# A change to a kernel

A Trainium2 kernel in raw Bass. Each change is traced through the code before it is run; then its result is given, and at the end why.

## The inputs

From the reference program:

~~~python
D_MODEL = 1024
BATCH = 1
SEQ = 256
DEPTH = 2
N_MIXERS = 2
N_HEADS = 8
HEAD_DIM = D_MODEL // N_HEADS
ATTN_WIDTH = N_HEADS * HEAD_DIM
BLOCK = 256
TOPK_BLOCKS = 3
QUERY_CHUNK = 32
CONV_WIDTH = 3
D_FF = int(math.ceil((8 * D_MODEL / 3) / 256) * 256)
N_ATTN_LAYERS = (DEPTH + 1) // 2
N_CONV_LAYERS = DEPTH // 2
EPS = 1e-6
N_A_LAYERS = DEPTH // 2
N_B_LAYERS = DEPTH - N_A_LAYERS
MIX_W = D_MODEL
MEM_LEN = 256
MEM_HEADS = 4
MEM_HEAD_DIM = 64
MEM_W = MEM_HEADS * MEM_HEAD_DIM
SEQ_MIX_W = MIX_W - MEM_W
HGRN_EXPAND = 128
HGRN_HEADS = SEQ_MIX_W // HGRN_EXPAND
HGRN_DK = HGRN_EXPAND
HGRN_DV = SEQ_MIX_W // HGRN_HEADS
HGRN_CHUNK = 64
SB_HEAD_DIM = 64
SB_HEADS = SEQ_MIX_W // SB_HEAD_DIM
SB_BLOCK = 128
A_IN_W = 4 * SEQ_MIX_W + MEM_W
B_IN_W = SEQ_MIX_W + MEM_W
N_GROUPS = 4
EXPERTS_PER_GROUP = 4
N_EXPERTS = N_GROUPS * EXPERTS_PER_GROUP
TOP_K_IN_GROUP = 2
D_EXPERT = 256
DEEPNORM_ALPHA = (2 * DEPTH) ** 0.25
DEEPNORM_BETA = (8 * DEPTH) ** -0.25
def setup_inputs(seed=0):
    out = dict(first_inputs(seed))
    for name, value in second_inputs(seed + 1).items():
        if name != "x":
            out[name + "_2"] = value
    return out
def setup_inputs(seed=0):
    import zlib
    import numpy as np
    out = dict(_drawn_inputs(seed))
    spreads = {}
    factors = {'norm_mix': 3.464,
     'norm_ffn': 4.515,
     'q_gain': 8.0,
     'k_gain': 8.0,
     'mem_2': 3.461,
     'a_gnorm_2': 8.0,
     'w_mem_kv_2': 2.999,
     'b_group_2': 8.0,
     'b_router_2': 8.0}
    for name, (base, spread) in spreads.items():
        noise = np.random.default_rng([zlib.crc32(name.encode()), seed]).standard_normal(out[name].shape)
        drawn = base * np.exp(spread * noise) if base else spread * noise
        out[name] = __import__('jax').numpy.asarray(drawn.astype(out[name].dtype))
    for name, factor in factors.items():
        out[name] = (out[name] * factor).astype(out[name].dtype)
    return out
~~~

## The kernel

This version passes the check below. Parts that the changes do not touch are left out, as marked.

~~~python
import math
from contextlib import ExitStack, contextmanager
import concourse.bass as bass
from concourse import mybir
F32 = mybir.dt.float32
F32R = mybir.dt.float32r
U8 = mybir.dt.uint8
I32 = mybir.dt.int32
ALU = mybir.AluOpType
ACT = mybir.ActivationFunctionType
AX = mybir.AxisListType
P = 128
S = 256
TT = S // P
D = 1024
KT = D // P
NC = 512
UK = 4
RAW = 6
SPL = 3
# ... lines 21 to 26 left out
GRP = 4
# ... lines 28 to 31 left out
EPS = 1e-6
LN_EPS = 1e-5
ALPHA = (2 * DEPTH) ** 0.25
class Count:
    def __init__(self, sem):
        self.sem, self.n, self.per, self.it = sem, 0, 0, None
    def value(self, ahead=0):
        return self.n + ahead if self.it is None else self.it * self.per + (self.n + ahead)
    def up(self, by=1):
        self.n += by
        return self.value()
# ... lines 43 to 68 left out
PLAN = stream_plan()
C_C, C_NMIX, C_NFFN, C_CONV, C_QG, C_KG, C_GN, C_BADA, C_LN = 0, 8, 24, 40, 64, 65, 66, 72, 168
NCOL = 232
def build(nc, A, out):
    ctx = ExitStack()
    with ctx:
# ... lines 75 to 79 left out
        wh = [sb(f"w_high{i}", [P, UK, NC], F32R) for i in range(SPL)]
        wl = [sb(f"w_low{i}", [P, UK, NC], F32R) for i in range(SPL)]
        xs = sb("x_rows", [P, TT, D])
        hh = sb("h_high", [P, KT, S], F32R)
        hl = sb("h_low", [P, KT, S], F32R)
# ... lines 85 to 88 left out
        tv = sb("rows", [P, TT, D])
        rows_at = nc.sbuf_base - TT * D * 4
        rows_hi = nc.alloc_sbuf_tensor_at("rows_high_part", [P, KT, S], F32R, offset=rows_at)
        W = sb("scratch", [P, 41 * 256])
# ... lines 93 to 95 left out
        Z = sb("small", [P, 8 * 256])
        ah = sb("act_high", [P, 2, S], F32R)
        al = sb("act_low", [P, 2, S], F32R)
        ident = sb("ident", [P, P])
# ... lines 100 to 107 left out
        st = sb("stats", [P, 65])
# ... lines 109 to 115 left out
        gb = W[:, 32 * 256:40 * 256].rearrange("p (g n) -> p g n", g=2)
# ... lines 117 to 141 left out
        ps = ctx.enter_context(nc.psum_tensor("ps", [P, 8, 512], F32))
# ... lines 143 to 156 left out
        unit_used = sem("unit_used")
        act_step = sem("act_step")
        dve_step = sem("dve_step")
# ... lines 160 to 164 left out
        root_ready = sem("root_ready")
        stat_ready = sem("stat_ready")
        x0_ready = sem("x0_ready")
        row0_ready = sem("row0_ready")
        xn_ready = sem("xn_ready")
        xt_ready = sem("xt_ready")
        v_ready = sem("v_ready")
        hh_ready = sem("hh_ready")
        h_ready = sem("h_ready")
# ... lines 174 to 178 left out
        x_ready = sem("x_ready")
# ... lines 180 to 238 left out
        first_halves = [cring[:, 0, :, :], cring[:, 1, :, :],
                        W[:, 16 * 256:24 * 256].rearrange("p (k n) -> p k n", k=UK),
                        W[:, 24 * 256:32 * 256].rearrange("p (k n) -> p k n", k=UK),
                        Z[:, :].rearrange("p (k n) -> p k n", k=UK),
                        FT[:, 8:16, :].rearrange("p (k a) t -> p k (a t)", k=UK),
                        cring[:, 0, :, :], cring[:, 1, :, :]]
        levels_in = FT[:, 16:20, :].rearrange("p a t -> p (a t)")
        def layer0_acc(c):
            return accw[:, c - 4 if c < 6 else c - 2, :]
        def mod(which):
            return modA[:, 8 * which:8 * which + 8], modB[:, 8 * which:8 * which + 8]
        def ln_cols(kind, layer):
            o = C_LN + 32 * kind + 8 * layer
            return cols[:, o:o + 8], cols[:, o + 16:o + 24]
        def two_rows(x):
            return x.rearrange("p (a c) -> p a c", a=2)
        spare = FT[:, 16:20, :].rearrange("p k t -> p (k t)")
        def moba_wave(w):
            heads = []
            for h in (2 * w, 2 * w + 1):
                q, k, v = FT[:, h, :], FT[:, 8 + h, :], tv[:, :, h * P:(h + 1) * P]
# ... lines 260 to 262 left out
            return dict(heads=heads, w=3 * P, spans=((0, P), (P, 3 * P)), turns=((0, 0), (P, P), (2 * P, 2 * P)),
                        blk=2 * w, nb=2, rows=P, turned=[two_rows(x) for x in (W[:, 20 * 256:24 * 256], W[:, 16 * 256:20 * 256], spare, W[:, 20 * 256:24 * 256])],
                        prob=[two_rows(spare), tv[:, :, NC:2 * NC], two_rows(Z[:, 0:1024]), two_rows(Z[:, 1024:2048])][w])
# ... lines 266 to 329 left out
        def _(sp):
# ... lines 331 to 466 left out
            xrd = Count(x_ready)
# ... lines 468 to 473 left out
        def _(pool):
# ... lines 475 to 493 left out
            xrd = Count(x_ready)
# ... lines 495 to 544 left out
        def _(act):
# ... lines 546 to 550 left out
            def split(j=0, waited=False):
                u = n[0] + j
                if u >= LIMIT:
                    return
                w = widths.get(u, NC)
                loaded = 32 * (u // RAW + 1)
                act.wait_ge(raw_loaded[u % RAW], loaded if hsp.it is None else hsp.it * 32 + loaded)
                if u >= SPL and not waited:
                    act.wait_ge(unit_used, used.up())
                act.activation(wh[u % SPL][:, :, 0:w], raw[u % RAW][:, :, 0:w], ACT.Copy).then_inc(h_split, 1)
                hsp.up()
            def ahead(upto):
                while n[0] < upto + SPL:
                    split()
                    n[0] += 1
            xt, v, hhr = Count(xt_ready), Count(v_ready), Count(hh_ready)
            rtr, xrd, x0r = Count(root_ready), Count(x_ready), Count(x0_ready)
            evac = Count(lin_evac)
            eps_col = {EPS: st[:, 60:61], LN_EPS: st[:, 61:62]}
            stat = Count(stat_ready)
            def root_of(src, width, eps):
                act.activation(st[:, 2:4], src, ACT.Sqrt, bias=eps_col[eps], scale=1.0 / width).then_inc(root_ready, 1)
                act.wait_ge(root_ready, rtr.up())
            def root_table():
                act.activation(st[:, 63:64], st[:, 60:61], ACT.Sqrt).then_inc(act_step, 1)
                act.wait_ge(act_step, step.up())
            sc0 = Count(scaled0)
            def ln_stats():
                root_table()
                act.wait_ge(stat_ready, stat.up())
                act.activation(st[:, 2:3], st[:, 57:58], ACT.Sqrt, bias=eps_col[LN_EPS]).then_inc(root_ready, 1)
                act.wait_ge(root_ready, rtr.up())
            def ln_rest(scale0=True):
                if scale0:
                    act.wait_ge(stat_ready, stat.up())
                    act.activation(xs[:, 0, :], xs[:, 0, :], ACT.Identity, bias=st[:, 6:7], scale=st[:, 4:5]).then_inc(scaled0, 1)
                    act.wait_ge(scaled0, sc0.up())
                act.wait_ge(stat_ready, stat.up())
                act.activation(st[:, 3:4], st[:, 59:60], ACT.Sqrt, bias=eps_col[LN_EPS]).then_inc(root_ready, 1)
                act.wait_ge(root_ready, rtr.up())
            def rms_stats(first=False):
                root_table()
                for t in range(TT):
                    if not first:
                        act.wait_ge(x_ready if t else x0_ready, (xrd if t else x0r).up())
# ... lines 596 to 616 stand in the diff
                    act.activation(hh[:, 2 * g:2 * g + 2, :], bank_k(g), ACT.Copy).then_inc(hh_ready, 1)
                    hhr.up()
            act.wait_ge(cols_loaded, 16)
            scr = Count(sc_ready)
            act.activation(scol[:, :], cols[:, C_C:C_C + 8], ACT.Exp, scale=-1.0).then_inc(sc_ready, 1)
# ... lines 622 to 624 left out
            rms_stats(True)
# ... lines 626 to 631 left out
            def chunk_ready(ph, c):
                ahead(PLAN[ph] + 2 * c + 1)
                act.wait_ge(unit_used, PLAN[ph] + 2 * c + 2)
            sqs, rsr, nrm = Count(sq_sum), Count(rs_ready), Count(normed)
            sq, rs = Z[:, 0:1024], Z[:, 1024:2048]
            def qk_rs():
# ... lines 638 to 640 left out
                act.activation(rs, ps[:, 4:6, :].rearrange("p a b -> p (a b)"), ACT.Ln, bias=eps_col[EPS], scale=1.0 / P).then_inc(act_step, 1)
                act.wait_ge(act_step, step.up())
                act.activation(rs, rs, ACT.Exp, scale=-0.5).then_inc(rs_ready, 1)
# ... lines 644 to 647 left out
            def head_out(src, dst):
                act.wait_ge(o_ready, orr.up())
                act.activation(dst, src, ACT.Copy).then_inc(oh_ready, 1)
                act.wait_ge(oh_ready, ohr.up())
            def exps(waves, banks, w):
                act.wait_ge(nmax_ready, nmx.up())
                for a in range(2):
                    for t, (c0, c1) in enumerate(waves[w]["spans"]):
                        c = 4 * (w % 2) + 2 * a + t
                        i = act.activation(waves[w]["prob"][:, a, c0:c1], score_banks(w, banks)[:, a, c0:c1], ACT.Exp,
                                           bias=st[:, 8 + c:9 + c], accum_out=st[:, 16 + c:17 + c])
# ... lines 659 to 661 left out
                        else:
                            i.then_inc(act_step, 1)
                            act.wait_ge(act_step, step.up())
            def qk_out(c):
                b = 4 * (0, 2, 1, 3)[c]
                act.wait_ge(unit_used, PLAN["qkv"] + 2 * c + 2)
                act.activation(FT[:, b:b + 4, :].rearrange("p k t -> p (k t)"),
                               pair().rearrange("p a b -> p (a b)"), ACT.Copy).then_inc(act_step, 1)
                act.wait_ge(act_step, step.up())
                act.activation(sq, pair().rearrange("p a b -> p (a b)"), ACT.Square).then_inc(lin_evac, 1)
                act.wait_ge(lin_evac, evac.up())
                lin[0] += 1
            def values_out(c):
                act.activation(tv[:, :, c * NC:(c + 1) * NC], pair(), ACT.Copy).then_inc(lin_evac, 1)
# ... lines 676 to 700 left out
            act.wait_ge(unit_used, PLAN["qkv"] + 10)
# ... lines 702 to 708 left out
            head_out(moba_out(0), ah[:, :, :])
            act.wait_ge(unit_used, PLAN["qkv"] + 12)
            head_out(moba_out(1), hh[:, 2:4, :])
            values_out(1)
            ahead(PLAN["wo0"])
            head_out(moba_out(2), hh[:, 4:6, :])
            head_out(moba_out(3), hh[:, 6:8, :])
            def mem_turn_out(l, w):
                act.wait_ge(pt_ready, ptr.up())
# ... lines 718 to 727 stand in the diff
            silr, atr, ahr = Count(sil_ready), Count(at_ready), Count(ah_ready)
            mtn = Count(mem_turned)
            def mem_part(g):
                act.wait_ge(mem_turned, mtn.up())
                act.activation(mem_h[:, 2 * g:2 * g + 2, :], ps[:, 3, :].rearrange("p (k t) -> p k t", k=2), ACT.Copy).then_inc(mem_high, 1)
            def ffn(ph, chunks, with_mem=False):
                def silu():
                    act.wait_ge(unit_used, used.up())
                    act.activation(Z[:, 0:512].rearrange("p (t n) -> p t n", t=2), ps[:, 0:2, 0:FW], ACT.Silu).then_inc(sil_ready, 1)
                    silr.up()
                def high():
                    act.wait_ge(at_ready, atr.up())
                    act.activation(ah[:, :, :], ps[:, 2, :].rearrange("p (k t) -> p k t", k=2), ACT.Copy).then_inc(ah_ready, 1)
                    ahr.up()
                def chunk(j, last=False):
# ... lines 743 to 752 left out
                split(1, True)
# ... lines 754 to 762 left out
                    chunk(0)
                    chunk(3)
                n[0] += 6 * loops
                for r in reversed(range(chunks - 1 - peeled - 2 * loops)):
# ... lines 767 to 776 stand in the diff
                hhr.up()
            for c in range(6):
                if c == 5:
                    ahead(PLAN["win"] + 10)
                    act.wait_ge(unit_used, PLAN["win"] + 11)
# ... lines 782 to 786 left out
                else:
                    i = act.activation(Z[:, 0:1024] if c % 2 == 0 else Z[:, 1024:2048],
# ... lines 789 to 800 left out
            act.wait_ge(x_ready, xrd.up())
            for l in range(DEPTH):
# ... lines 803 to 805 left out
                act.activation(mk[:, l, :, :].rearrange("p b m -> p (b m)"), pair(0, 1).rearrange("p a b -> p (a b)"), ACT.Copy).then_inc(act_step, 1)
                act.wait_ge(act_step, step.up())
# ... lines 808 to 811 left out
            def features(b0, nb, func, last=True, skip=0, scale=1.0):
                src = pair().rearrange("p a (b t) -> p (a b) t", t=S)[:, skip:skip + nb, :]
                act.activation(FT[:, b0:b0 + nb, :], src, func, scale=scale).then_inc(lin_evac if last else act_step, 1)
                act.wait_ge(lin_evac if last else act_step, (evac if last else step).up())
            def rows(c0, w):
                act.activation(tv[:, :, c0:c0 + w], pair()[:, :, 0:w], ACT.Copy).then_inc(lin_evac, 1)
# ... lines 818 to 820 left out
            def done(c):
                act.wait_ge(unit_used, PLAN["a_in"] + 2 * c + 2)
# ... lines 823 to 910 left out
            def root_logs(a):
                act.wait_ge(sq_sum, sqs.up())
                act.activation(two_heads(kd, a), ps[:, a, :].rearrange("p (b t) -> p b t", t=S), ACT.Ln, bias=eps_col[EPS],
                               scale=1.0 / P).then_inc(act_step, 1)
# ... lines 915 to 944 left out
            def moe(ph, scale, shift):
# ... lines 946 to 972 left out
                def high():
                    act.wait_ge(at_ready, atr.up())
                    act.activation(ah[:, :, 0:P], ps[:, 1, 0:S].rearrange("p (k s) -> p k s", k=2), ACT.Copy).then_inc(ah_ready, 1)
                    ahr.up()
# ... lines 977 to 1117 left out
        def _(dve):
# ... lines 1119 to 1123 left out
            def split(j=0):
                u = n[0] + j
                if u >= LIMIT:
                    return
                w = widths.get(u, NC)
                dve.wait_ge(h_split, hsp.up())
                dve.tensor_tensor(wl[u % SPL][:, :, 0:w], raw[u % RAW][:, :, 0:w],
                                             wh[u % SPL][:, :, 0:w].bitcast(F32), ALU.subtract).then_inc(l_split, 1)
                lsp.up()
            def ahead(upto):
                while n[0] < upto + SPL:
                    split()
                    n[0] += 1
            rtr, xrd, x0r = Count(root_ready), Count(x_ready), Count(x0_ready)
            xn, xt, v, hhr, hr = Count(xn_ready), Count(xt_ready), Count(v_ready), Count(hh_ready), Count(h_ready)
# ... lines 1139 to 1152 left out
            dve.tensor_scalar(st[:, 62:63], cols[:, C_QG:C_QG + 1], P ** -0.5, None, ALU.mult).then_inc(dve_step, 1)
            dve.wait_ge(dve_step, step.up())
            dve.wait_ge(sc_ready, 1)
            dve.tensor_scalar(scol[:, :], scol[:, :], 1.0, None, ALU.add).then_inc(dve_step, 1)
            dve.wait_ge(dve_step, step.up())
            dve.reciprocal(scol[:, :], scol[:, :]).then_inc(dve_step, 1)
            dve.wait_ge(dve_step, step.up())
            dve.tensor_tensor(scol[:, :], scol[:, :], cols[:, C_C:C_C + 8], ALU.mult).then_inc(dve_step, 1)
# ... lines 1161 to 1179 left out
            def mod_cols(layer, which, bank):
                dve.wait_ge(mod_sums, msum.up())
                m = ps[:, bank, 0:16]
                b = cols[:, C_BADA + 48 * layer + 24 * which:C_BADA + 48 * layer + 24 * which + 16]
                gain = cols[:, (C_NFFN if which else C_NMIX) + 8 * layer:(C_NFFN if which else C_NMIX) + 8 * layer + 8]
                o = slice(8 * which, 8 * which + 8)
                dve.tensor_tensor(modB[:, o], m[:, 0:8], b[:, 0:8], ALU.add).then_inc(dve_step, 1)
                dve.wait_ge(dve_step, step.up())
                dve.tensor_tensor(modA[:, o], m[:, 8:16], b[:, 8:16], ALU.add).then_inc(dve_step, 1)
                dve.wait_ge(dve_step, step.up())
                dve.scalar_tensor_tensor(modA[:, o], modA[:, o], 1.0, gain, ALU.add, ALU.mult).then_inc(mod_taken, 1)
                dve.wait_ge(mod_taken, mtk.up())
            def mod_gate(g, bank):
                dve.wait_ge(mod_sums, msum.up())
                dve.tensor_tensor(gb[:, g, :], ps[:, bank:bank + 2, :].rearrange("p a b -> p (a b)"), gb[:, g, :], ALU.add).then_inc(mod_taken, 1)
                dve.wait_ge(mod_taken, mtk.up())
            def rms_apply():
                dve.wait_ge(root_ready, rtr.up())
                dve.reciprocal(st[:, 4:6], st[:, 2:4]).then_inc(dve_step, 1)
                dve.wait_ge(dve_step, step.up())
                dve.tensor_scalar(tv[:, 0, :], xs[:, 0, :], st[:, 4:5], None, ALU.mult).then_inc(dve_step, 1)
# ... lines 1201 to 1206 stand in the diff
                dve.wait_ge(hh_ready, hhr.up())
                dve.tensor_tensor(hl[:, 2 * g:2 * g + 2, :], bank_k(g),
# ... lines 1209 to 1224 stand in the diff
                    low(g)
                xt.n += 4
            def first_ada(h):
                acc = acc_of(0, h // 2)
                dve.wait_ge(ada_first[h % 6], 32 if h >= 6 else 16)
                for k in range(UK):
                    w, s = first_halves[h][:, k, :], scol[:, UK * (h % 2) + k:UK * (h % 2) + k + 1]
                    if k == 0 and h in (0, 2, 4, 6):
                        i = dve.tensor_scalar(acc, w, s, None, ALU.mult)
                    else:
                        i = dve.scalar_tensor_tensor(acc, w, s, acc, ALU.mult, ALU.add)
# ... lines 1236 to 1247 left out
            def qk_norm(c):
# ... lines 1249 to 1252 left out
                dve.scalar_tensor_tensor(f, f, gain, Z[:, 1024:2048], ALU.mult, ALU.mult).then_inc(normed, 1)
                dve.wait_ge(normed, nrm.up())
            r0r = Count(row0_ready)
            sr, nmx = Count(s_ready), Count(nmax_ready)
            er, pr, ohr, olr = Count(e_ready), Count(p_ready), Count(oh_ready), Count(ol_ready)
            def head_low(src, h, dst):
                dve.wait_ge(oh_ready, ohr.up())
                dve.tensor_tensor(dst, src, h.bitcast(F32), ALU.subtract).then_inc(ol_ready, 1)
                dve.wait_ge(ol_ready, olr.up())
            def maxima(waves, banks, w):
# ... lines 1263 to 1265 left out
                for t, (c0, c1) in enumerate(m["spans"]):
                    dve.tensor_reduce(
                        st[:, 8 + 4 * b + t:12 + 4 * b:2], s[:, :, c0:c1], AX.X, ALU.max, negate=True).then_inc(nmax_ready if t else dve_step, 1)
# ... lines 1269 to 1320 left out
            head_low(moba_out(0), ah[:, :, :], al[:, :, :])
            ada(0, 8, acc_of(0, 8), parts=(1,))
            head_low(moba_out(1), hh[:, 2:4, :], hl[:, 2:4, :])
            ahead(PLAN["wo0"])
            head_low(moba_out(2), hh[:, 4:6, :], hl[:, 4:6, :])
            head_low(moba_out(3), hh[:, 6:8, :], hl[:, 6:8, :])
            ada(0, 9, acc_of(0, 9))
# ... lines 1328 to 1349 stand in the diff
            def mem_rest(g):
                dve.wait_ge(mem_high, mhi.up())
                dve.tensor_tensor(mem_l[:, 2 * g:2 * g + 2, :], ps[:, 3, :].rearrange("p (k t) -> p k t", k=2),
                                  mem_h[:, 2 * g:2 * g + 2, :].bitcast(F32), ALU.subtract).then_inc(mem_low, 1)
            def ffn(ph, chunks, weight, extra=None, first_extra=None, tail=None):
                def product(c, r=0):
                    dve.wait_ge(sil_ready, silr.up())
                    for t in range(TT):
                        sil = Z[:, t * FW:(t + 1) * FW]
                        up = ps[:, t, FW:2 * FW]
                        dve.scalar_tensor_tensor(
                            Z[:, 512 + t * FW:512 + (t + 1) * FW], sil, weight(t, c), up, ALU.mult, ALU.mult).then_inc(act_ready, 1)
                        acr.up()
                def low_part():
                    dve.wait_ge(ah_ready, ahr.up())
                    dve.tensor_tensor(al[:, :, :], ps[:, 2, :].rearrange("p (k t) -> p k t", k=2),
                                                 ah[:, :, :].bitcast(F32), ALU.subtract).then_inc(a_split, 1)
# ... lines 1367 to 1395 left out
                        chunk(it * 2 + (r + 1 + 2 * peeled), 3 * r, extra and (lambda: extra(r, it)))
                n[0] += 6 * (loops - peeled)
                rest = chunks - 1 - 2 * loops
                for q in range(rest):
# ... lines 1400 to 1413 stand in the diff
            cu = FT[:, 0:8, :]
            cy = FT[:, 8:16, :]
            def gated_low(g):
                dve.wait_ge(hh_ready, hhr.up())
                dve.tensor_tensor(hl[:, 4 * g:4 * g + 4, :], Z[:, 1024 * g:1024 * g + 1024].rearrange("p (k t) -> p k t", k=4),
                                            hh[:, 4 * g:4 * g + 4, :].bitcast(F32), ALU.subtract).then_inc(h_ready, 1)
                hr.up()
            for c in range(6):
# ... lines 1422 to 1433 left out
                if c in (2, 3):
                    f = cu[:, 4 * (c - 2):4 * (c - 1), :].rearrange("p k t -> p (k t)")
                    dve.tensor_tensor(f, f, Z[:, 1024 * (c % 2):1024 * (c % 2) + 1024], ALU.mult).then_inc(lin_taken, 1)
                    dve.wait_ge(lin_taken, ptk.up())
                    for k in range(4 * (c - 2), 4 * (c - 1)):
                        w = lambda j: cols[:, C_CONV + 8 * j + k:C_CONV + 8 * j + k + 1]
                        dve.tensor_scalar(cy[:, k, :], cu[:, k, :], w(2), None, ALU.mult).then_inc(dve_step, 1)
                        dve.wait_ge(dve_step, step.up())
                        dve.scalar_tensor_tensor(cy[:, k, 1:S], cu[:, k, 0:S - 1], w(1), cy[:, k, 1:S], ALU.mult, ALU.add).then_inc(dve_step, 1)
                        dve.wait_ge(dve_step, step.up())
                        dve.scalar_tensor_tensor(cy[:, k, 2:S], cu[:, k, 0:S - 2], w(0), cy[:, k, 2:S], ALU.mult, ALU.add).then_inc(dve_step, 1)
                        dve.wait_ge(dve_step, step.up())
                if c >= 4:
                    z = Z[:, 1024 * (c % 2):1024 * (c % 2) + 1024]
                    dve.tensor_tensor(z, z, cy[:, 4 * (c - 4):4 * (c - 3), :].rearrange("p k t -> p (k t)"), ALU.mult).then_inc(lin_taken, 1)
                    dve.wait_ge(lin_taken, ptk.up())
            gated_low(1)
# ... lines 1451 to 1457 stand in the diff
            add_gated(1, "mem")
            ahead(PLAN["mem"] + 1)
            transposed_plain()
            ahead(PLAN["mem"] + 3)
# ... lines 1462 to 1473 left out
            dve.scalar_tensor_tensor(kd, f, -1.0, f, ALU.mult, ALU.min).then_inc(qk_in, 1)
# ... lines 1475 to 1477 left out
            dve.scalar_tensor_tensor(pfx, f, 0.0, kd, ALU.min, ALU.subtract).then_inc(dve_step, 1)
            dve.wait_ge(dve_step, step.up())
            dve.scalar_tensor_tensor(sfx, f, 0.0, kd, ALU.max, ALU.add).then_inc(qk_in, 1)
            dve.wait_ge(qk_in, dkr.up())
            ahead(PLAN["a_in"] + 5)
            for m in (1, 2, 4, 8, 16, 32):
                pairs = block_decay(m).rearrange("p h (b c) -> p h b c", c=2)
                dve.tensor_tensor(block_decay(2 * m), pairs[:, :, :, 0], pairs[:, :, :, 1],
                                  ALU.add).then_inc(sums_ready if m == 32 else dve_step, 1)
# ... lines 1487 to 1490 left out
            dve.tensor_tensor(qd, q, pfx, ALU.mult).then_inc(dk_ready, 1)
# ... lines 1492 to 1815 left out
        def _(pe):
            lsp, used = Count(l_split), Count(unit_used)
            n = [0]
            def mm3(o, h1, l1, h2, l2, start, stop):
                pe.matmul(o, h1, h2, start=start, stop=False, skip_group_check=True)
                pe.matmul(o, h1, l2, start=False, stop=False, skip_group_check=True)
                return pe.matmul(o, l1, h2, start=False, stop=stop, skip_group_check=True)
            def unit_rows(u, bank, k0, w, first, last, rows0=False, fresh=()):
                pe.wait_ge(l_split, lsp.up())
                for t in range(TT):
                    for k in range(UK):
                        tok = slice(t * P, (t + 1) * P)
# ... lines 1828 to 1832 left out
                    if rows0 and t == 0:
                        i.then_inc(row0_ready, 1)
                        r0r.up()
                i.then_inc(unit_used, 1)
                used.up()
            def bank_of_h(fresh, k):
                if fresh and k % 2 == 0:
                    pe.wait_ge(h_ready, hr.up())
# ... lines 1841 to 1850 left out
            evac, r0r = Count(lin_evac), Count(row0_ready)
            lin = [0]
            def chunk(kind, w=NC, fresh=False, between=None):
# ... lines 1854 to 1856 left out
                for q in range(2):
                    if kind == "rows":
                        unit_rows(n[0], lambda t: ps[:, pair + t, :], UK * q, w, q == 0, q == 1)
                    else:
                        pe.wait_ge(l_split, lsp.up())
                        unit_features(n[0], pair, w // P, UK * q, q == 0, q == 1, fresh).then_inc(unit_used, 1)
                        used.up()
                    n[0] += 1
                    if between and q == 0:
                        between()
                lin[0] += 1
            hr, xrd = Count(h_ready), Count(x_ready)
            olr = Count(ol_ready)
            def out_rows(fresh=False, begun=False):
                for c in range(2):
                    for q in range(1 if begun and c == 0 else 0, 2):
                        unit_rows(n[0], lambda t: ps[:, 4 + 2 * t + c, :], UK * q, NC, q == 0, q == 1, c == q == 1,
                                  ((0,) if q else (0, 2)) if fresh and c == 0 else ())
                        n[0] += 1
            xn, xt = Count(xn_ready), Count(xt_ready)
            def transposes(src):
                for g in range(4):
                    for k in range(2):
                        for t in range(TT):
                            c = (2 * g + k) * P
# ... lines 1882 to 1887 stand in the diff
                for _ in range(count):
                    pe.matmul(ps[:, bank, 0:P], ones[:, :], ident[:, :], start=True, stop=True)
            def acc_of(layer, c):
                if layer == 0:
                    return ft_acc[:, c % 10, :] if c < 4 or c >= 10 else layer0_acc(c)
                return ft_acc[:, c + 2, :] if c < 8 else accw[:, c - 4, :]
            def mod_cols(layer, which, bank, cs=range(4)):
                for c in cs:
                    for q in range(4):
                        i = pe.matmul(ps[:, bank, 4 * c + q:4 * c + q + 1], acc_of(layer, 6 * which + c)[:, q * P:(q + 1) * P],
                                      ones[:, 0:1], start=True, stop=True)
                if c == 3:
                    i.then_inc(mod_sums, 1)
                    msum.up()
# ... lines 1902 to 1927 left out
            pe.wait_ge(xn_ready, xn.up())
# ... lines 1929 to 1979 left out
            def mixed_chunk(pair, after_unit):
                pe.wait_ge(lin_evac, evac.up())
                for q in range(2):
                    pe.wait_ge(l_split, lsp.up())
                    unit_features(n[0], pair, 2, UK * q, q == 0, q == 1)
                    for t in range(TT):
                        for k in range(UK):
                            tok = slice(t * P, (t + 1) * P)
# ... lines 1988 to 1995 left out
            def half_rows(bank, k0, t, first, last):
                if t == 0:
                    pe.wait_ge(l_split, lsp.up())
                u, tok = n[0] % SPL, slice(t * P, (t + 1) * P)
# ... lines 2000 to 2043 left out
            def head_rows(c, q):
                pe.wait_ge(l_split, lsp.up())
                u = n[0] % SPL
                for t in range(TT):
                    tok = slice(t * P, (t + 1) * P)
                    for k in range(UK):
                        if c == t == q == 0 and k % 2 == 0:
                            pe.wait_ge(ol_ready, olr.up())
                        high, low = (ah[:, k, tok], al[:, k, tok]) if q == 0 and k < 2 else (hh[:, UK * q + k, tok], hl[:, UK * q + k, tok])
                        i = mm3(ps[:, 4 + 2 * t + c, :], high, low, wh[u][:, k, :], wl[u][:, k, :],
                                q == 0 and k == 0, q == 1 and k == UK - 1)
                    if c == q == 1 and t == 0:
                        i.then_inc(row0_ready, 1)
                        r0r.up()
                i.then_inc(unit_used, 1)
# ... lines 2059 to 2065 left out
            chunk("features", between=lambda: turn_and_sums(0))
# ... lines 2067 to 2070 left out
            chunk("rows", between=lambda: turn_and_sums(1))
            moba_scores(2)
            moba_scores(3)
            chunk("rows", between=turns_and_outs)
            pe.wait_ge(pt_evac, len(MOBA))
            head_rows(0, 0)
            moba_outs(2)
            moba_outs(3)
            head_rows(1, 0)
# ... lines 2080 to 2091 stand in the diff
            def mem_turn(g):
                if g:
                    pe.wait_ge(mem_low, mlo.up())
                else:
                    pe.wait_ge(mem_loaded, 16)
                for k in range(2):
                    for t in range(TT):
                        c = (2 * g + k) * P
                        i = pe.transpose(ps[:, 3, k * S + t * P:k * S + (t + 1) * P], tv[:, t, c:c + P], ident[:, :])
                i.then_inc(mem_turned, 1)
            def ffn(ph, chunks, fresh=True, before_last=None, with_mem=False):
                def gate_up(j, fresh=False):
                    for q in range(2):
                        pe.wait_ge(l_split, lsp.up())
                        u = n[0] + j + q
                        for t in range(TT):
                            for k in range(UK):
                                bank_of_h(fresh and t == 0, k)
                                tok = slice(t * P, (t + 1) * P)
                                i = mm3(ps[:, t, :], hh[:, UK * q + k, tok], hl[:, UK * q + k, tok],
                                        wh[u % SPL][:, k, :], wl[u % SPL][:, k, :], q == 0 and k == 0, q == 1 and k == UK - 1)
                        i.then_inc(unit_used, 1)
                        used.up()
                def turn():
                    pe.wait_ge(act_ready, acr.up(2))
                    for k in range(2):
                        for t in range(TT):
                            i = pe.transpose(ps[:, 2, k * S + t * P:k * S + (t + 1) * P],
                                             Z[:, 512 + t * FW + k * P:512 + t * FW + (k + 1) * P], ident[:, :])
                    i.then_inc(at_ready, 1)
                    atr.up()
                def down(j, first, last):
# ... lines 2124 to 2137 stand in the diff
                    used.up()
                gate_up(0, fresh)
                n[0] += 2
                turn()
# ... lines 2142 to 2168 left out
                if before_last:
                    before_last()
                down(0, False, True)
                n[0] += 1
            def ffn_gate(layer):
# ... lines 2174 to 2185 stand in the diff
                    pe.wait_ge(ada_used, usedd.up(4))
                    mod_gate(1, 0, 4)
                if c == 2:
                    pe.wait_ge(ada_used, usedd.up(4))
                elif c == 3:
                    pe.wait_ge(ada_used, usedd.up(4))
                chunk("features", fresh=c == 0, between=(lambda: mod_cols(1, 1, 7, (2 * c - 4, 2 * c - 3))) if c in (2, 3) else None)
            pe.wait_ge(mod_taken, mtk.up(2))
            for q in range(2):
                pe.wait_ge(h_ready, hr.up())
# ... lines 2196 to 2204 stand in the diff
            for l in range(DEPTH):
                if l:
                    pe.wait_ge(x_ready, 4)
                    transposes(xs)
                pe.wait_ge(lin_evac, evac.up())
                pair = 2 * (lin[0] % 2)
                for q in range(2):
                    pe.wait_ge(l_split, lsp.up())
                    unit_features(n[0], pair, 2, UK * q, q == 0, q == 1, x=(mem_h, mem_l))
                    for t in range(TT):
                        for k in range(UK):
                            tok = slice(t * P, (t + 1) * P)
                            u = n[0]
                            i = mm3(ps[:, pair + 1, t * S:(t + 1) * S], mem_h[:, UK * q + k, tok], mem_l[:, UK * q + k, tok],
                                    wh[u % SPL][:, k, 256:512], wl[u % SPL][:, k, 256:512],
                                    q == 0 and k == 0 and t == 0, q == 1 and k == UK - 1)
                    i.then_inc(unit_used, 1)
# ... lines 2222 to 2232 left out
            def gate_block(i):
# ... lines 2234 to 2245 left out
                if b == blocks - 1:
                    j.then_inc(unit_used, 1)
# ... lines 2248 to 2254 left out
            for l in range(9):
                for u in range(2):
# ... lines 2257 to 2263 left out
                    for j in range(3):
                        h = 3 * u + j
                        if l < 8:
                            for t in range(TT):
                                tok = slice(t * P, (t + 1) * P)
# ... lines 2269 to 2302 left out
            keep_busy(4, 3)
# ... lines 2304 to 2306 left out
            def after_norm(count, fill):
                keep_busy(fill, 0)
                for t in range(TT):
                    if t:
                        pe.wait_ge(x_ready, count)
                    else:
                        pe.wait_ge(scaled0, sc0.up())
                    for g in range(4):
                        for k in range(2):
                            c = (2 * g + k) * P
                            i = pe.transpose(ps[:, 4 + g, k * S + t * P:k * S + (t + 1) * P], xs[:, t, c:c + P], ident[:, :])
                        if t:
                            i.then_inc(xt_ready, 1)
                            xt.up()
                    if t == 0:
                        keep_busy(3, 0)
            def router():
                keep_busy(11, 0)
                pe.wait_ge(rw_low, rwlr.up())
                for k in range(KT):
                    bank_of_h(True, k)
                    for t in range(TT):
                        tok = slice(t * P, (t + 1) * P)
                        pe.matmul(ps[:, 3, 40 * t:40 * t + 40], hh[:, k, tok], rwr[:, k, :], start=k == t == 0, stop=False, skip_group_check=True)
                        i = pe.matmul(ps[:, 3, 40 * t:40 * t + 20], hl[:, k, tok], rwh[:, k, :], start=False, stop=k == KT - 1,
# ... lines 2332 to 2339 left out
            def moe(applied):
# ... lines 2341 to 2427 left out
                def down(c):
                    first, last = c % GRP == 0, c % GRP == GRP - 1
# ... lines 2430 to 2583 left out
~~~

## The check

Each version is built for the chip and then run in the instruction-level simulator with its race detector on. The run must end, and the outputs must be finite and agree with the reference within bounds. A version can fail by a data race, a semaphore race, a deadlock, NaN or inf, wrong values, a read of memory that it has not written, or a refusal by the build. The simulator fills memory that was never written with NaN and refuses most reads of bytes that still belong to an earlier tile.

## Change 1, to the kernel above

~~~diff
--- before.py
+++ after.py
@@ -596,21 +596,38 @@
                     act.activation(tv[:, t, :], xs[:, t, :], ACT.Square, accum_out=st[:, t:t + 1]).then_inc(act_step, 1)
                     act.wait_ge(act_step, step.up())
                 root_of(st[:, 0:2], D, EPS)
+            def rms_quarters():
+                for a in range(2):
+                    for t in range(TT):
+                        c = slice(a * NC, (a + 1) * NC)
+                        last = a == t == 1
+                        act.wait_ge(x_ready if last else x0_ready, (xrd if last else x0r).up())
+                        act.activation(tv[:, t, c], xs[:, t, c], ACT.Square, accum_out=st[:, 32 + 2 * a + t:33 + 2 * a + t]).then_inc(act_step, 1)
+                        act.wait_ge(act_step, step.up())
+                        if a:
+                            act.activation(st[:, 2 + t:3 + t], st[:, 34 + t:35 + t], ACT.Sqrt, bias=st[:, 36 + t:37 + t], scale=1.0 / D).then_inc(root_ready, 1)
+                            rtr.up()
+                    if a == 0:
+                        act.activation(st[:, 36:38], st[:, 32:34], ACT.Identity, bias=eps_col[EPS], scale=1.0 / D).then_inc(act_step, 1)
+                        act.wait_ge(act_step, step.up())
             def bank_k(g):
                 return ps[:, 4 + g, :].rearrange("p (k t) -> p k t", k=2)
             def transposed_mod(scale, shift, taken):
                 if taken:
                     act.wait_ge(mod_taken, taken)
-                for g in range(0, 4, 2):
-                    act.wait_ge(xt_ready, xt.up(2))
+                for g in range(4):
+                    act.wait_ge(xt_ready, xt.up())
                     for q in range(2):
-                        k, b = 2 * g + 2 + q, ps[:, 5 + g, q * S:(q + 1) * S]
-                        act.activation(b, b, ACT.Identity, bias=shift[:, k:k + 1], scale=scale[:, k:k + 1]).then_inc(act_step, 1)
-                        act.wait_ge(act_step, step.up())
-                    act.wait_ge(v_ready, v.up())
-                    for j in (g, g + 1):
-                        act.activation(hh[:, 2 * j:2 * j + 2, :], bank_k(j), ACT.Copy).then_inc(hh_ready, 1)
-                        hhr.up()
+                        k, b = 2 * g + q, ps[:, 4 + g, q * S:(q + 1) * S]
+                        i = act.activation(b if g >= 2 else hh[:, k, :], b, ACT.Identity, bias=shift[:, k:k + 1], scale=scale[:, k:k + 1])
+                        if g >= 2 or q == 0:
+                            i.then_inc(act_step, 1)
+                            step.up()
+                    if g >= 2:
+                        act.wait_ge(act_step, step.value())
+                        i = act.activation(hh[:, 2 * g:2 * g + 2, :], bank_k(g), ACT.Copy)
+                    i.then_inc(hh_ready, 1)
+                    hhr.up()
             def transposed():
                 for g in range(4):
                     act.wait_ge(xt_ready, xt.up())
@@ -718,10 +735,10 @@
                 act.activation(turned(w, MEM[l][w]), ps[:, 4 + 2 * w:6 + 2 * w, :], ACT.Copy).then_inc(pt_evac, 1)
                 act.wait_ge(pt_evac, pte.up())
             def wo(ph):
-                ahead(PLAN[ph] + 1)
-                ahead(PLAN[ph] + 4)
+                ahead(PLAN[ph] + 3)
+                root_table()
             def norm_first(which, taken):
-                rms_stats()
+                rms_quarters()
                 transposed_mod(*mod(which), taken)
             wo("wo0")
             norm_first(1, 3)
@@ -767,10 +784,11 @@
                     chunk(0, r == 0)
                     n[0] += 3
                 high()
-                split(-1)
+                n[0] -= 1
             ffn("ffn0", NFF)
+            root_table()
+            norm_first(0, 5)
             ahead(PLAN["win"])
-            norm_first(0, 5)
             ptk = Count(lin_taken)
             def gated_high(g):
                 act.activation(hh[:, 4 * g:4 * g + 4, :], Z[:, 1024 * g:1024 * g + 1024].rearrange("p (k t) -> p k t", k=4), ACT.Copy).then_inc(hh_ready, 1)
@@ -1201,6 +1219,16 @@
                 dve.wait_ge(dve_step, step.up())
                 dve.tensor_scalar(tv[:, 1, :], xs[:, 1, :], st[:, 5:6], None, ALU.mult).then_inc(xn_ready, 1)
                 dve.wait_ge(xn_ready, xn.up())
+            def rms_halves(between=None):
+                for t in range(TT):
+                    dve.wait_ge(root_ready, rtr.up())
+                    dve.reciprocal(st[:, 4 + t:5 + t], st[:, 2 + t:3 + t]).then_inc(dve_step, 1)
+                    dve.wait_ge(dve_step, step.up())
+                    dve.tensor_scalar(tv[:, t, :], xs[:, t, :], st[:, 4 + t:5 + t], None, ALU.mult).then_inc(xn_ready, 1)
+                    xn.up()
+                    if t == 0 and between:
+                        between()
+                dve.wait_ge(xn_ready, xn.value())
             def bank_k(g):
                 return ps[:, 4 + g, :].rearrange("p (k t) -> p k t", k=2)
             def low(g):
@@ -1209,16 +1237,21 @@
                                             hh[:, 2 * g:2 * g + 2, :].bitcast(F32), ALU.subtract).then_inc(h_ready, 1)
                 hr.up()
             def transposed_mod(scale, shift):
-                for g in range(0, 4, 2):
+                for g in range(2):
                     dve.wait_ge(xt_ready, xt.up())
                     for q in range(2):
                         k = 2 * g + q
-                        b = ps[:, 4 + g, q * S:(q + 1) * S]
                         dve.tensor_scalar(
-                            b, b, scale[:, k:k + 1], shift[:, k:k + 1], ALU.mult, ALU.add).then_inc(v_ready if q else dve_step, 1)
-                        dve.wait_ge(v_ready if q else dve_step, (v if q else step).up())
-                    xt.n += 1
-                for g in range(4):
+                            Z[:, k * S:(k + 1) * S], ps[:, 4 + g, q * S:(q + 1) * S], scale[:, k:k + 1], shift[:, k:k + 1],
+                            ALU.mult, ALU.add).then_inc(dve_step, 1)
+                        step.up()
+                    dve.wait_ge(dve_step, step.value())
+                    dve.wait_ge(hh_ready, hhr.up())
+                    dve.tensor_tensor(hl[:, 2 * g:2 * g + 2, :], Z[:, 512 * g:512 * g + 512].rearrange("p (k t) -> p k t", k=2),
+                                      hh[:, 2 * g:2 * g + 2, :].bitcast(F32), ALU.subtract).then_inc(h_ready, 1)
+                    hr.up()
+                xt.n += 2
+                for g in (2, 3):
                     low(g)
             def transposed_plain():
                 for g in range(4):
@@ -1328,22 +1361,24 @@
             def wo(ph):
                 ahead(PLAN[ph] + 2)
             def add_gated(g, after):
-                dve.wait_ge(row0_ready, r0r.up())
-                for t in range(TT):
-                    if t:
-                        dve.wait_ge(unit_used, PLAN[after])
-                    y = ps[:, 4 + 2 * t:6 + 2 * t, :]
-                    dve.tensor_tensor(tv[:, t, :].rearrange("p (a n) -> p a n", a=2), y,
-                                         gb[:, g, :].rearrange("p (a n) -> p a n", a=2), ALU.mult).then_inc(dve_step, 1)
-                    dve.wait_ge(dve_step, step.up())
-                    dve.tensor_tensor(xs[:, t, :], xs[:, t, :], tv[:, t, :], ALU.add).then_inc(x_ready if t else x0_ready, 1)
-                    dve.wait_ge(x_ready if t else x0_ready, (xrd if t else x0r).up())
-                ahead(PLAN[after] - 1)
+                for a in range(2):
+                    for t in range(TT):
+                        c = slice(a * NC, (a + 1) * NC)
+                        if a == t == 1:
+                            dve.wait_ge(unit_used, PLAN[after])
+                        elif a == 0 and g == 0:
+                            dve.wait_ge(unit_used, PLAN[after] - 1)
+                        else:
+                            dve.wait_ge(row0_ready, r0r.up())
+                        dve.tensor_tensor(tv[:, t, c], ps[:, 4 + 2 * t + a, :], gb[:, g, c], ALU.mult).then_inc(dve_step, 1)
+                        dve.wait_ge(dve_step, step.up())
+                        last = a == t == 1
+                        dve.tensor_tensor(xs[:, t, c], xs[:, t, c], tv[:, t, c], ALU.add).then_inc(x_ready if last else x0_ready, 1)
+                        (xrd if last else x0r).up()
             ahead(PLAN["wo0"] + 1)
             ahead(PLAN["wo0"] + 2)
             add_gated(0, "ffn0")
-            mod_cols(0, 1, 3)
-            rms_apply()
+            rms_halves(lambda: mod_cols(0, 1, 3))
             transposed_mod(*mod(1))
             silr, acr, ahr, asp = Count(sil_ready), Count(act_ready), Count(ah_ready), Count(a_split)
             mhi = Count(mem_high)
@@ -1400,14 +1435,13 @@
                     chunk(2 * loops + 1 + q, 0, tail and (lambda: tail(q)), q == rest - 1)
                     n[0] += 3
                 low_part()
-                split(-1)
+                n[0] -= 1
             def ada_in_loop(r, it):
                 ada(0, 10 + r, ft_acc[:, bass.ds(it * 2 + r, 1), :].rearrange("p a n -> p (a n)"), it)
             ffn("ffn0", NFF, lambda t, c: 1.0, ada_in_loop, tail=lambda q: ada(0, 18 + q, ft_acc[:, 8 + q, :]))
             mod_gate(1, 0)
             add_gated(1, "win")
-            mod_cols(1, 0, 3)
-            rms_apply()
+            rms_halves(lambda: mod_cols(1, 0, 3))
             transposed_mod(*mod(0))
             evac, ptk = Count(lin_evac), Count(lin_taken)
             evac.n = 6
@@ -1451,7 +1485,7 @@
             ahead(PLAN["wout"])
             wo("wout")
             add_gated(0, "ffn1")
-            rms_apply()
+            rms_halves()
             transposed_mod(*mod(1))
             ffn("ffn1", NFF, lambda t, c: 1.0, first_extra=lambda r: ada(1, 10 + r, acc_of(1, 10 + r)))
             mod_gate(1, 0)
@@ -1882,6 +1916,18 @@
                             i = pe.transpose(ps[:, 4 + g, k * S + t * P:k * S + (t + 1) * P], src[:, t, c:c + P], ident[:, :])
                     i.then_inc(xt_ready, 1)
                     xt.up()
+            def turn_halves(fill):
+                for t in range(TT):
+                    pe.wait_ge(xn_ready, xn.up())
+                    for g in range(4):
+                        for k in range(2):
+                            c = (2 * g + k) * P
+                            i = pe.transpose(ps[:, 4 + g, k * S + t * P:k * S + (t + 1) * P], tv[:, t, c:c + P], ident[:, :])
+                        if t:
+                            i.then_inc(xt_ready, 1)
+                            xt.up()
+                    if t == 0:
+                        keep_busy(fill, 0)
             usedd, msum, mtk = Count(ada_used), Count(mod_sums), Count(mod_taken)
             ft_acc = FT[:, :, :].rearrange("p (c a) t -> p c (a t)", a=2)
             def keep_busy(count, bank):
@@ -2080,12 +2126,10 @@
             pe.wait_ge(ol_ready, olr.up(2))
             head_rows(0, 1)
             head_rows(1, 1)
-            keep_busy(8, 0)
             pe.wait_ge(ada_used, usedd.up(8))
             mod_cols(0, 1, 3)
-            keep_busy(8, 0)
-            pe.wait_ge(xn_ready, xn.up())
-            transposes(tv)
+            keep_busy(3, 0)
+            turn_halves(2)
             pe.wait_ge(mod_taken, mtk.up())
             acr, atr, asp = Count(act_ready), Count(at_ready), Count(a_split)
             mlo = Count(mem_low)
@@ -2124,14 +2168,14 @@
                     pe.wait_ge(a_split, asp.up())
                     pe.wait_ge(l_split, lsp.up())
                     u = n[0] + j
-                    for t in range(TT):
-                        for k in range(2):
-                            tok = slice(t * P, (t + 1) * P)
-                            for h in range(2):
-                                i = mm3(ps[:, 4 + 2 * t + h, :], ah[:, k, tok], al[:, k, tok],
-                                        wh[u % SPL][:, 2 * k + h, :], wl[u % SPL][:, 2 * k + h, :],
-                                        first and k == 0, last and k == 1)
-                        if last and t == 0:
+                    order = [(t, k, h) for h in range(2) for t in range(TT) for k in range(2)] if last else \
+                        [(t, k, h) for t in range(TT) for k in range(2) for h in range(2)]
+                    for t, k, h in order:
+                        tok = slice(t * P, (t + 1) * P)
+                        i = mm3(ps[:, 4 + 2 * t + h, :], ah[:, k, tok], al[:, k, tok],
+                                wh[u % SPL][:, 2 * k + h, :], wl[u % SPL][:, 2 * k + h, :],
+                                first and k == 0, last and k == 1)
+                        if last and k == 1 and not t == h == 1:
                             i.then_inc(row0_ready, 1)
                             r0r.up()
                     i.then_inc(unit_used, 1)
@@ -2174,12 +2218,10 @@
                 pe.wait_ge(ada_used, usedd.up(4))
                 mod_gate(layer, 1, 0)
             ffn("ffn0", NFF, before_last=lambda: ffn_gate(0))
-            keep_busy(4, 2)
             pe.wait_ge(ada_used, usedd.up(8))
             mod_cols(1, 0, 3)
-            keep_busy(6, 2)
-            pe.wait_ge(xn_ready, xn.up())
-            transposes(tv)
+            keep_busy(3, 2)
+            turn_halves(2)
             pe.wait_ge(mod_taken, mtk.up(2))
             for c in range(6):
                 if c == 1:
@@ -2196,9 +2238,8 @@
                 for c in range(2):
                     unit_rows(n[0], lambda t: ps[:, 4 + 2 * t + c, :], UK * q, NC, q == 0, q == 1, c == q == 1)
                     n[0] += 1
-            keep_busy(26, 0)
-            pe.wait_ge(xn_ready, xn.up())
-            transposes(tv)
+            keep_busy(10, 0)
+            turn_halves(2)
             ffn("ffn1", NFF, before_last=lambda: ffn_gate(1), with_mem=True)
             pe.wait_ge(mod_taken, mtk.up())
             pe.wait_ge(mem_low, mlo.up())
~~~

### Trace

1. Hunks in order.
- ACT: new `rms_quarters` (tv, xs, st[32:38], st[2:4], x0_ready, x_ready, root_ready); `transposed_mod` now goes bank by bank, g<2 straight from bank 4+g into hh, g>=2 in place; the v_ready wait goes.
- ACT `wo`: `ahead(PLAN[ph] + 3)`, `root_table()`; `norm_first` calls `rms_quarters`.
- ACT ffn tail: `split(-1)` becomes `n[0] -= 1`; `ahead(PLAN["win"])` moves after the norm.
- DVE: new `rms_halves` (st[4:6], tv, xn_ready twice).
- DVE `transposed_mod`: g<2 reads banks 4, 5 into Z[0:1024], then hl.
- DVE `add_gated`: four quarters, new waits, trailing `ahead(PLAN[after] - 1)` removed.
- DVE ffn tail: `n[0] -= 1`; `rms_halves` at three sites.
- PE: `turn_halves` (banks 4..7, xn_ready, xt_ready, keep_busy on bank 0); `down` reordered, three row0_ready increments when last; shorter keep_busy.

2. Do the split changes starve PE? Let F = PLAN["ffn0"]; wo0 has four units, so PLAN["wo0"] = F-4. `ahead(upto)` splits while n < upto+3. Old ACT reached unit F+2 before the norm; new `ahead(F-1)` reaches F+1, waiting unit_used >= F-1 (u-2), which PE gives without ACT's norm. DVE reaches unit F (`ahead(wo0+2)`); PE needs only F-1 before the norm. The removed DVE `ahead(F-1)` split F+1; the opening of `ffn` must now do it, and those lines are left out. At the ffn tail, `split(-1)` split unit n-1; `n[0] -= 1` leaves it to the next `ahead`, on both engines alike, so h_split and l_split keep the same sequence. PE's last `down` uses an earlier unit, given that the old tail split was a look-ahead. No starvation follows from printed lines.

3. Quarter waits in `add_gated`, g=0 after wo0. PE order: head_rows(0,0), (1,0), (0,1), (1,1), bank 4+2t+c. unit_used reaches F-1 after head_rows(0,1), which closes c=0: banks 4 and 6. DVE (a0,t0) and (a0,t1) wait F-1 and read banks 4, 6 while PE writes 5, 7: different banks. (a1,t0) waits row0_ready, incremented once at `c == q == 1 and t == 0`, bank 5 closed. (a1,t1) waits F. One row0 wait against one increment. After wout the loop is `for q ... for c`, units (0,0),(0,1),(1,0),(1,1); the third closes c=0, so PLAN["ffn1"]-1 matches as well.

4. g=1 after `down(0, False, True)`. New order for last: h0t0 (bank 4), h0t1 (bank 6), h1t0 (bank 5), h1t1 (bank 7), increments at k==1 for the first three; the last carries unit_used. DVE waits row0 for (0,0) bank 4, (0,1) bank 6, (1,0) bank 5, unit_used for bank 7. Three against three, matching banks, and matmuls complete in program order. Each bank keeps k=0 before k=1, so accumulation is unchanged. Whether the later MoE reuses row0_ready counts through `r0r` lies in lines left out.

5. x0_ready/x_ready. DVE increments x0 three times, x once per call; ACT `rms_quarters` waits x0 three times, x once, in the same (a,t) order. After ffn1, `add_gated(1, "mem")` also gives three x0 increments, and ACT has only `act.wait_ge(x_ready, xrd.up())`; any later x0 user would sit in lines left out. x_ready remains one per call, so PE's `wait_ge(x_ready, 4)` still names the fourth call. The DVE self-wait on x_ready is gone: `rms_halves` reads xs[t] after root_ready, which ACT issues after squares that waited on x0/x; for t=0 root 1 follows (a1,t0), covering both halves of row 0. Covered through ACT.

6. tv writers. DVE writes tv[t,c] as a temporary, ACT Square overwrites it after the x0 increment of the add that read it. DVE `rms_halves` writes tv[:,0,:] after root 1, when both ACT squares of t=0 have completed (act_step waits). ACT's (a1,t1) square touches tv[:,1,512:1024], disjoint. Ordered.

7. Values of the root. st[36+t] = st[32+t]/D + eps; root = sqrt(st[34+t]/D + st[36+t]), the full mean plus eps. The Identity waits act_step before use as bias. `root_table` writes st[63] only. Whether st[32:38] is live elsewhere at that time is in lines left out. ACT does not wait its own root_ready, yet DVE's reciprocal waits it, and the next write of st[2:4] comes a full phase later.

8. `turn_halves`. PE t=0 transposes into banks 4..7 after xn 1. Is bank 7 still read by DVE's (a1,t1) multiply? DVE waits dve_step for that multiply before it reaches `rms_halves`, so xn 1 follows it. The `between` call `mod_cols(0, 1, 3)` reads bank 3 while PE writes 4..7 and bank 0. At the second site `keep_busy(fill, 0)` writes bank 0, which DVE `mod_gate(1, 0)` reads; DVE waits mod_taken there before `add_gated`, and xn 1 follows, so closed. xt_ready: four increments at t=1, as before.

9. Banks 4 and 5 in the new `transposed_mod`. ACT, g=0: `act.wait_ge(xt_ready, xt.up())`, value base+1, then `act.activation(hh[:, k, :], b, ...)` with `b = ps[:, 4 + g, q * S:(q + 1) * S]`, a read of bank 4, all 128 partitions. DVE, g=0: `dve.wait_ge(xt_ready, xt.up())`, the same value base+1, then `dve.tensor_scalar(Z[...], ps[:, 4 + g, q * S:(q + 1) * S], ...)`, a read of bank 4, the same bytes. Does anything order the two? ACT's last waits before its read are `mod_taken` (taken) and xt_ready; DVE's are xn_ready and xt_ready. The DVE wait `hh_ready` comes after its two PSUM reads, and the v_ready wait that separated the engines in the old code was removed on both sides. In the old code DVE owned banks 4, 6 and ACT banks 5, 7 until v_ready, and `low(g)` read a bank only after hh_ready. Now both engines are released by the same increment onto the same bank. The Trainium skill, page "PSUM — Partial Sum Buffer", states that two engines on one bank and quadrant at once raise PSUM_COLLISION, a ScalarE read with a VectorE read included, with wrong data to the readers. g=1 repeats this on bank 5 at base+2: DVE has waited hh 1 only, and ACT's g=1 reads are unordered with DVE's. This occurs first at the norm after wo0.

10. Remaining places. Banks 6, 7: ACT writes in place, waits `step.value()`, copies, increments hh_ready; `low(2)`, `low(3)` wait hh_ready: ordered. hh_ready: one increment per g, four waits on DVE; for g<2 it sits on the q=1 activation while q=0 increments act_step, so DVE's read of hh[:,2g] relies on ACT's FIFO order. `xt.n += 2` keeps the DVE count at four. In the ffn, Z[0:512] written by DVE is later overwritten by ACT silu after unit_used, which follows h_ready through `bank_of_h`. ACT's write of hh comes after xt_ready, past PE's reads. PSUM source with a pointer scalar is legal for DVE.

11. Weighing. Counts in steps 2 to 5 close, so no hang precedes the norm after wo0. The unordered ACT and DVE reads of banks 4 and 5 in step 9 are present on every schedule, as no semaphore links them, and are met at the first `transposed_mod` call of that phase. The doubt is whether the race detector counts read against read as a bank conflict; the skill page counts it as a collision. The forecast is a data race of the PSUM bank conflict kind.

Verdict before the run: it fails with a data race (chance of passing: 30 in 100).

### Result

The version failed with a data race.

~~~text
PsumBankConflict: PSUM bank conflict (core 0): DVE READ(ps) and the earlier Activation READ(ps) both use PSUM bank 4, partitions 0-31, and nothing orders them: the earlier instruction is Activation instruction #7 and engine DVE is only synchronized with Activation instructions through #6.
Prior Instruction I-1288 : ACT Activation wait:S[xt_ready]>=1 out=[dt.float32r@h_high_set:[[2048, 128], [1, 256]]] in=[dt.float32@ps_set+2048:[[4096, 128], [1, 256]], dt.float32@mod_shift_set:[[16, 128], [1, 1]], dt.float32@mod_scale_set:[[16, 128], [1, 1]], 0] func=ActivationFunctionType.Identity  update:S[act_step]++1
Current Instruction I-3074 : DVE TensorScalarPtr wait:S[xt_ready]>=1 out=[dt.float32@small_set:[[2048, 128], [1, 256]]] in=[dt.float32@ps_set+2048:[[4096, 128], [1, 256]], dt.float32@mod_scale_set:[[16, 128], [1, 1]], dt.float32@mod_shift_set:[[16, 128], [1, 1]]] op0=AluOpType.mult reverse0=False op1=AluOpType.add reverse1=False apply_transpose=False is_tensor_scalar_addr=False is_scalar_tensor_tensor=False is_tensor_tensor_scan=False negate_second_output=False  update:S[dve_step]++1
~~~

## Trying a fix

Step 9 found this fault. Activation I-1288 and DVE I-3074 both wait only for `xt_ready` >= 1, then read bank 4; DVE knows Activation through #6, and the read is #7. Bank 5 has the same gap. DVE must take `hh_ready` before its PSUM reads.

~~~diff
--- before.py
+++ after.py
@@ -1240,4 +1240,5 @@
                 for g in range(2):
                     dve.wait_ge(xt_ready, xt.up())
+                    dve.wait_ge(hh_ready, hhr.up())
                     for q in range(2):
                         k = 2 * g + q
@@ -1247,5 +1248,4 @@
                         step.up()
                     dve.wait_ge(dve_step, step.value())
-                    dve.wait_ge(hh_ready, hhr.up())
                     dve.tensor_tensor(hl[:, 2 * g:2 * g + 2, :], Z[:, 512 * g:512 * g + 512].rearrange("p (k t) -> p k t", k=2),
                                       hh[:, 2 * g:2 * g + 2, :].bitcast(F32), ALU.subtract).then_inc(h_ready, 1)
~~~

`hh_ready` sits on the ACT q=1 read, and q=0 precedes it in the same queue, so both reads of bank 4, and then of bank 5, end before DVE starts there. ACT moves on to other banks. The wait is moved, so four increments still meet four waits, and ACT needs nothing from DVE inside this function but `mod_taken`, which DVE increments before its own `transposed_mod`, so no cycle arises. The remaining risk is a second fault in left-out uses of `st[:, 32:38]`, `row0_ready` or `x0_ready`, or in the unit counts. Chance of passing: 73 in 100.

The patched version passed the check.

The run confirms that the patch cures the fault with the rest of the change kept; the patched version was not run on a chip. What it gives up is the overlap of ACT and DVE on one bank: DVE now starts each of banks 4 and 5 after ACT's `hh_ready`. The cause's "DVE must take `hh_ready` before its PSUM reads" is too strong: giving the two engines different banks would also do.

## Why change 1 failed

The deciding rule is stated in the message and in the Trainium skill, page "PSUM — Partial Sum Buffer": two engines on one bank and quadrant at once collide, read against read included. On a chip this raises PSUM_COLLISION and gives wrong data to readers whenever they overlap (not run).

Before the change, DVE took banks 4 and 6 and ACT banks 5 and 7, until `act.wait_ge(v_ready, v.up())`.

The trace in hindsight. Step 9 decided it, but steps 9 and 11 placed it wrongly. "This occurs first at the norm after wo0" is false. The message shows `xt_ready>=1`, the first increment, at ACT instruction #7. That is likely the earlier `transposed_mod` call after `rms_stats(True)` and PE's first `transposes`, whose call sites are left out. The result settles step 11's doubt: the detector counts read against read. Steps 2, 4, 5 and 7 rested partly on left-out lines, and the first run stopped before them. The patched version leaves those parts of the change as they were and ran to the end, so its pass supports these steps in the simulator.

To carry over. When a change reassigns which engine evacuates which PSUM bank, list each bank's readers with the semaphore value that releases each one. Two engines that reach the same bank and quadrant can collide even if both only read, unless semaphores order their accesses; being released by the same increment gives no such order.
